# Modulated transformer block with Fourier and windowed-attention mixing and routed experts

A Trainium2 kernel in Tile, and a series of changes to it. Each change is traced through the code, then its result is given.

The kernel streams weight tiles through the `wp` ring, splits each one that feeds a matmul into a high and a low part on the Scalar and Vector engines, and accumulates three matmuls per product in PSUM. It runs an adaptive normalisation, a Fourier branch and a windowed attention branch, merges them with sigmoid gates, and adds the projected result to `x1`. During that projection it computes router logits in `plg`, preloads the first expert weights into `wxa`, and accumulates the last modulation row in `ada_state[3]`. The expert phase gathers tokens by rank with one-hot matmuls, runs four experts per `quad` from a ring of weight slots, and repeats in a runtime loop when an expert has more than 32 tokens. Tile tracks the reads and writes of each tile and orders the engines, while the left and right pool stacks decide which bytes are reused.

## The inputs

The reference program's inputs, by name, type and shape:

~~~text
x: float32 [1, 256, 2048]
c: float32 [1, 2048]
norm1_g: float32 [1, 2048]
norm2_g: float32 [1, 2048]
ada_w: float32 [1, 2048, 12288]
ada_b: float32 [1, 12288]
mix_in_w: float32 [1, 2048, 4096]
na_rpb: float32 [1, 16, 15, 31]
na_out_w: float32 [1, 1024, 2048]
fourier_out_w: float32 [1, 1024, 2048]
branch_gate_w: float32 [1, 2048, 4096]
branch_gate_b: float32 [1, 4096]
mix_out_w: float32 [1, 2048, 2048]
router_group_w: float32 [1, 2048, 4]
router_group_b: float32 [1, 4]
router_expert_w: float32 [1, 2048, 32]
router_expert_b: float32 [1, 32]
expert_w_gate: float32 [1, 32, 2048, 512]
expert_w_up: float32 [1, 32, 2048, 512]
expert_w_down: float32 [1, 32, 512, 2048]
final_g: float32 [2048]
~~~

## The kernel

This version passes the check below.

~~~python
from contextlib import ExitStack
import numpy as np
import concourse.bass as bass
import concourse.tile as tile
from concourse import mybir
F32 = mybir.dt.float32
F32R = mybir.dt.float32r
I32 = mybir.dt.int32
AF = mybir.ActivationFunctionType
OP = mybir.AluOpType
AX = mybir.AxisListType
P = 128
D = 2048
T = 256
KC = D // P
EPS = 1e-6
NEG = -1e30
NE = 32
CAP = 32
NQ = NE // 4
WIN = (0, 32, 96, 128)
C_ID, C_LT, C_ONE, C_IOTA, C_DESC, C_THR, C_END = 0, 128, 256, 384, 416, 448, 456
V_SH1, V_SC1, V_SH2, V_SC2, V_N1, V_N2, V_GB = 0, 16, 32, 48, 64, 80, 96
def const_table():
    t = np.zeros((P, C_END), np.float32)
    i = np.arange(P)
    t[:, C_ID:C_ID + P] = np.eye(P)
    t[:, C_LT:C_LT + P] = i[:, None] < i[None, :]
    t[:, C_ONE:C_ONE + P] = 1
    t[:, C_IOTA:C_IOTA + 32] = np.arange(32)
    t[:, C_DESC:C_DESC + 32] = 32 - np.arange(32)
    t[:, C_THR:C_THR + 8] = CAP * np.arange(8)
    return t
def dft_tables():
    n = np.arange(256)
    tok = (n % 4) * 64 + n // 4
    a = 2 * np.pi * ((n[:, None] * n[None, :]) % 256) / 256
    f = np.concatenate([np.cos(a)[:, :129], np.sin(a)[:, 1:128]], 1) / 16
    b = 2 * np.pi * ((tok[:, None] * tok[None, :]) % 256) / 256
    t = np.stack([f, np.cos(b) / 16, np.sin(b) / 16])
    t = t.reshape(3, 2, P, 256).transpose(2, 0, 1, 3)
    return np.ascontiguousarray(t.reshape(P, 3 * 512)).astype(np.float32)
def build(tc, A, out, dbg=None):
    nc = tc.nc
    PS = bass.MemoryType.PSUM
    dbg = dbg or {}
    def pool(name, side="left", bufs=1, space=None, **kw):
        es = ExitStack()
        if space is None:
            p = es.enter_context(tc.tile_pool(name=name, bufs=bufs, side=side, **kw))
        else:
            p = es.enter_context(tc.tile_pool(name=name, bufs=bufs, space=space, **kw))
        return p, es
    cp, _cp = pool("cp")
    r0, _r0 = pool("r0", "right")
    wp, _wp = pool("wp", "right", bufs=NW)
    acc, _acc = pool("acc", bufs=4, space=PS)
    att, _att = pool("att", space=PS)
    mp, _mp = pool("mp", bufs=2, space=PS)
    uid = [0]
    def nm(s):
        uid[0] += 1
        return f"{s}_{uid[0]}"
    def mps():
        return mp.tile([P, 512], F32, tag="m", name=nm("m"))
    def s4(shape, s, dt=F32):
        return r0.tile(shape, dt, tag="s4", bufs=6, name=nm(s))
    turn = [1]
    def a8(s, shape=(P, D), where=None):
        if where is None:
            turn[0] ^= 1
            where = turn[0]
        return r0.tile(list(shape), F32, tag=f"a8{where}", bufs=1, name=nm(s))
    def load(src):
        w = wp.tile([P, 1024], F32, tag="w", name=nm("w"))
        nc.sync.dma_start(w, src)
        return w
    def split(src, hi, lo):
        nc.scalar.copy(hi, src)
        nc.vector.tensor_tensor(lo, src, hi.bitcast(F32), op=OP.subtract)
    def split_w(w):
        hi, lo = s4([P, 1024], "hi", F32R), s4([P, 1024], "lo", F32R)
        split(w, hi, lo)
        return hi, lo
    def mm(ps, lhsT, rhs, start, stop):
        return nc.tensor.matmul(ps, lhsT, rhs, start=start, stop=stop, skip_group_check=True)
    def t_part(w, accs, hh, hl, kc0, first, last):
        hi, lo = split_w(w)
        for blk in range(4):
            ps = accs[blk // 2][:, blk % 2, :]
            for kj in range(2):
                kc = kc0 + kj
                c = slice(kj * 512 + blk * 128, kj * 512 + blk * 128 + 128)
                mm(ps, hi[:, c], hh(kc), first and kj == 0 and blk % 2 == 0, False)
                mm(ps, hi[:, c], hl(kc), False, False)
                mm(ps, lo[:, c], hh(kc), False, last and kj == 1)
    def n_part(w, accs, hh, hl, kc0, first, last):
        hi, lo = split_w(w)
        for tb in range(2):
            ps = accs[tb].rearrange("p a b -> p (a b)")
            t = slice(tb * P, tb * P + P)
            for kj in range(2):
                a, b = hh(kc0 + kj)[:, t], hl(kc0 + kj)[:, t]
                c = slice(kj * 512, kj * 512 + 512)
                mm(ps, a, hi[:, c], first and kj == 0, False)
                mm(ps, b, hi[:, c], False, False)
                mm(ps, a, lo[:, c], False, last and kj == 1)
    def acc_tiles():
        return [acc.tile([P, 2, 256], F32, tag="acc", name=nm("acc")) for _ in range(2)]
    def rstd_of(pl, ss, n):
        v, s, r, t = (pl.tile([P, n], F32, name=nm(x)) for x in ("rv", "rs", "rr", "rt"))
        nc.vector.tensor_scalar(v, ss, 1.0 / D, EPS, op0=OP.mult, op1=OP.add)
        nc.scalar.activation(s, v, AF.Sqrt)
        nc.vector.reciprocal(r, s)
        nc.vector.tensor_tensor(t, r, r, op=OP.mult)
        nc.vector.tensor_tensor(t, t, v, op=OP.mult)
        nc.vector.tensor_scalar(t, t, -0.5, 1.5, op0=OP.mult, op1=OP.add)
        nc.vector.tensor_tensor(r, r, t, op=OP.mult)
        return r
    def show(name, ap):
        if name in dbg:
            nc.sync.dma_start(dbg[name], ap)
    cst = cp.tile([P, C_END], F32, name="cst")
    c16 = cp.tile([16, P], F32, name="c16")
    vec = cp.tile([P, P], F32, name="vec")
    vecT = cp.tile([P, P], F32, name="vecT")
    condT = cp.tile([P, KC], F32, name="condT")
    wr = cp.tile([P, KC, 36], F32, name="wr")
    rb = cp.tile([1, 36], F32, name="rb")
    ident = cst[:, C_ID:C_ID + P]
    ones = cst[:, C_ONE:C_ONE + P]
    nc.scalar.dma_start(c16, A["c"])
    nc.scalar.dma_start(cst, A["cst"])
    nc.scalar.dma_start(vec, A["vec"])
    xt = [a8("xt") for _ in range(2)]
    for tb in range(2):
        nc.scalar.dma_start(xt[tb], A["x"][:, tb, :])
    nc.gpsimd.dma_start(wr, A["wr"])
    nc.gpsimd.dma_start(rb, A["rb"])
    ra, _ra = pool("ra", "right")
    rf, _rf = pool("rf", "right")
    mg, _mg = pool("mg")
    r1, _r1 = pool("r1")
    hh = r1.tile([P, KC, T], F32R, name="hh")
    hl = r1.tile([P, KC, T], F32R, name="hl")
    xp, _xp = pool("xp")
    condR = xp.tile([P, D], F32, name="condR")
    for i in range(2):
        crow = wp.tile([P, 1024], F32, tag="w", name=nm("crow"))
        nc.sync.dma_start(crow[0:1, :], A["c"].rearrange("a b -> (a b)")[None, 1024 * i:1024 * i + 1024])
        for j in range(2):
            ps = acc.tile([P, 512], F32, tag="acc", name=nm("pc"))
            mm(ps, ones[0:1, :], crow[0:1, 512 * j:512 * j + 512], True, True)
            nc.scalar.activation(condR[:, 1024 * i + 512 * j:1024 * i + 512 * j + 512], ps, AF.Silu)
    nc.scalar.activation(c16, c16, AF.Silu)
    pt = mps()
    nc.tensor.transpose(pt[:, :16], c16, ident[:16, :16])
    nc.vector.tensor_copy(condT, pt[:, :16])
    pt = mps()
    nc.tensor.transpose(pt[:, :P], vec, ident)
    nc.vector.tensor_copy(vecT, pt[:, :P])
    def hhf(kc):
        return hh[:, kc, :]
    def hlf(kc):
        return hl[:, kc, :]
    def dot(w, dst, kh):
        nc.vector.scalar_tensor_tensor(w, w, 1.0, condR[:, 1024 * kh:1024 * kh + 1024], op0=OP.mult, op1=OP.mult,
                                       accum_out=dst)
    def mac(a, w, kc, first):
        if first:
            nc.vector.tensor_scalar(a, w, condT[:, kc:kc + 1], None, op0=OP.mult)
        else:
            nc.vector.scalar_tensor_tensor(a, w, condT[:, kc:kc + 1], a, op0=OP.mult, op1=OP.add)
    def modulation(dst, parts, k, vs, vc, vn):
        bi = [vecT[:, v + k.start:v + k.stop] for v in (vs, vc, vn)]
        nc.vector.tensor_tensor(dst, parts[:, :, :, 0], parts[:, :, :, 1], op=OP.add)
        nc.vector.tensor_tensor(dst[:, 0], dst[:, 0], bi[0], op=OP.add)
        nc.vector.scalar_tensor_tensor(dst[:, 1], dst[:, 1], 1.0, bi[1], op0=OP.add, op1=OP.add)
        nc.vector.tensor_tensor(dst[:, 1], dst[:, 1], bi[2], op=OP.mult)
    ada1_q = [(pr, i, u, kh) for pr in range(8) for i in range(2) for u in range(2) for kh in range(2)]
    ada1_n = len(ada1_q)
    ada1_parts = {}
    def ada1_some(n):
        for _ in range(min(n, len(ada1_q))):
            pr, i, u, kh = ada1_q.pop(0)
            if (i, u, kh) == (0, 0, 0):
                ada1_parts[pr] = xp.tile([P, 2, 2, 2], F32, tag="ap", bufs=2, name=nm("ap"))
            dot(load(A["ada1"][u, 2 * pr + i, kh]), ada1_parts[pr][:, u, i, kh:kh + 1], kh)
            if (i, u, kh) == (1, 1, 1):
                h_pair(pr)
    def h_pair(pr):
        k = slice(2 * pr, 2 * pr + 2)
        ab = xp.tile([P, 2, 2], F32, tag="ab", bufs=2, name=nm("ab"))
        modulation(ab, ada1_parts.pop(pr), k, V_SH1, V_SC1, V_N1)
        hf = s4([P, 2, T], "hf")
        nc.vector.tensor_scalar(hf[:, 0, :], xT[:, 2 * pr, :], ab[:, 1, 0:1], ab[:, 0, 0:1], op0=OP.mult, op1=OP.add)
        nc.scalar.activation(hf[:, 1, :], xT[:, 2 * pr + 1, :], AF.Identity, bias=ab[:, 0, 1:2], scale=ab[:, 1, 1:2])
        split(hf, hh[:, k, :], hl[:, k, :])
    def col_sums(a, n):
        ps = mps()
        for j in range(4):
            mm(ps[32 * j:32 * j + 32, 0:n], ones[:, 0:32], a[:, n * j:n * j + n], True, True)
        t = s4([P, n], "cs")
        nc.scalar.copy(t, ps[:, 0:n])
        pt = mps()
        for i in range(n // P):
            nc.tensor.transpose(pt[:, P * i:P * i + P], t[:, P * i:P * i + P], ident)
        return pt[:, 0:n].rearrange("p (i j r) -> p j i r", j=4, r=32)[:, :, :, 0]
    ada_q = [(part, kc, hf) for part in (2, 1, 0, 3) for kc in range(KC) for hf in range(2)]
    ada_state, res = {}, {}
    def ada_cols(a, part):
        cs = col_sums(a, 512)
        d = cp.tile([P, 16], F32, name=nm("ab2"))
        nc.vector.tensor_copy(d.rearrange("p (j i) -> p j i", j=4), cs)
        if part == 1:
            nc.vector.tensor_tensor(d, d, vecT[:, V_SH2:V_SH2 + 16], op=OP.add)
        else:
            nc.vector.scalar_tensor_tensor(d, d, 1.0, vecT[:, V_SC2:V_SC2 + 16], op0=OP.add, op1=OP.add)
            nc.vector.tensor_tensor(d, d, vecT[:, V_N2:V_N2 + 16], op=OP.mult)
        return d
    def ada_rows(a, dst):
        for cb in range(4):
            pr = mps()
            mm(pr, ones, a[:, 512 * cb:512 * cb + 512], True, True)
            nc.scalar.copy(dst[:, 512 * cb:512 * cb + 512], pr)
        return dst
    def ada_load():
        part, kc, hf = ada_q.pop(0)
        if (kc, hf) == (0, 0):
            a = ada_state[part] = a8("ada")
            if part in (0, 3):
                nc.gpsimd.memset(a, 0.0)
                nc.gpsimd.dma_start(a[0:1, :], A["ada_b_row"][part // 3:part // 3 + 1, :])
        w = load(A["ada2"][part, kc, hf])
        def go():
            a = ada_state[part]
            mac(a[:, 1024 * hf:1024 * hf + 1024], w, kc, kc == 0 and part in (1, 2))
            if (kc, hf) == (KC - 1, 1):
                if part == 0:
                    res["g1"] = ada_rows(a, a8("g1r"))
                elif part in (1, 2):
                    res[part] = ada_cols(a, part)
        return go
    def ada_some(n):
        for _ in range(min(n, len(ada_q))):
            ada_load()()
    def section(kind, src, a, b, n, ada=1):
        acs = acc_tiles()
        f = t_part if kind == "t" else n_part
        for s in range(n):
            f(load(src[s]), acs, a, b, 2 * s, s == 0, s == n - 1)
            ada_some(ada)
        return acs
    qkv = {0: [ra.tile([P, 1024], F32, tag=t, name=nm(t)) for t in "qkv"]}
    us = [rf.tile([P, 1024], F32, name=nm("u")) for _ in range(2)]
    m = [mg.tile([P, 4, T], F32, tag="m", bufs=4, name=nm("m")) for _ in range(4)]
    first = [("t", A["mixw"][6], us[0], 1.0), ("t", A["mixw"][7], us[1], 1.0),
             ("t", A["mixw"][0], qkv[0][0], 0.125), ("t", A["mixw"][1], qkv[0][1], 1.0),
             ("n", A["mixw"][2], qkv[0][2], 1.0)]
    first += [("t", A["gatew"][4 + s], m[s].rearrange("p a b -> p (a b)"), 1.0) for s in range(4)]
    ss1 = xp.tile([P, 2], F32, name="ss1")
    xT = xp.tile([P, KC, T], F32, name="xT")
    xTv = xT.rearrange("p k t -> p (k t)")
    for tb in range(2):
        nc.scalar.activation(xTv[:, tb * D:tb * D + D], xt[tb], AF.Square, accum_out=ss1[:, tb:tb + 1])
    rs1 = rstd_of(xp, ss1, 2)
    for tb in range(2):
        nc.vector.tensor_scalar(xt[tb], xt[tb], rs1[:, tb:tb + 1], None, op0=OP.mult)
    for k2 in range(8):
        px = acc.tile([P, 512], F32, tag="acc", name=nm("px"))
        for i in range(2):
            for tb in range(2):
                kc = 2 * k2 + i
                nc.tensor.transpose(px[:, T * i + P * tb:T * i + P * tb + P], xt[tb][:, kc * P:kc * P + P], ident)
        pv = px.rearrange("p (a b) -> p a b", a=2)
        (nc.scalar.copy if k2 % 2 else nc.vector.tensor_copy)(xT[:, 2 * k2:2 * k2 + 2, :], pv)
    ada1_some(8)
    at_u, mp_u = att.tile([P, 2, 512], F32, tag="s", name="at_u"), [mps(), mps()]
    fixed = [[x.rearrange("p (a b) -> p a b", a=2) for x in v] for v in ((at_u[:, 0], at_u[:, 1]), mp_u)]
    count = 0
    for p in range(4):
        order = [(si, s) for s in range(2) for si in range(4)] + [(si, s) for si in range(4, 9) for s in range(2)]
        opened = {}
        for si, s in order:
            kind, src, dst, scale = first[si]
            if s == 0:
                opened[si] = fixed[si] if si < 2 else acc_tiles()
            acs = opened[si]
            st, en = (p == 0 or si > 1) and s == 0, (p == 3 or si > 1) and s == 1
            (t_part if kind == "t" else n_part)(load(src[2 * p + s]), acs, hhf, hlf, 4 * p + 2 * s, st, en)
            count += 1
            want = 8 + 2 * count if count <= 4 else 16 + (count - 4 + LEAD) * 16 // 18
            ada1_some(want - (ada1_n - len(ada1_q)))
            if not ada1_q:
                ada_some(1)
            if not en:
                continue
            for b in range(2):
                o = dst[:, 512 * b:512 * b + 512]
                i = acs[b].rearrange("p a b -> p (a b)")
                if p == 0 or si < 2:
                    nc.scalar.activation(o, i, AF.Copy, scale=scale)
                else:
                    nc.vector.scalar_tensor_tensor(o, i, scale, o, op0=OP.mult, op1=OP.add)
    _xp.close()
    def sig(dst, src, c):
        nc.scalar.activation(dst, src, AF.Sigmoid, bias=vecT[:, V_GB + c:V_GB + c + 1])
    for s in range(4):
        for blk in range(4):
            sig(m[s][:, blk, :], m[s][:, blk, :], 16 + 4 * s + blk)
    gp_, _gp = pool("gp")
    def gate_section(s):
        acs = section("t", A["gatew"][s], hhf, hlf, 8)
        g = gp_.tile([P, 4, T], F32, tag="g", bufs=3, name=nm("g"))
        for blk in range(4):
            sig(g[:, blk, :], acs[blk // 2][:, blk % 2, :], 4 * s + blk)
        return g
    yp, _yp = pool("yp")
    yfh = yp.tile([P, 8, T], F32R, tag="h", name="yfh")
    yfl = yp.tile([P, 8, T], F32R, tag="l", name="yfl")
    fh = rf.tile([P, 4, 2, 256], F32R, name="fh")
    fl = rf.tile([P, 4, 2, 256], F32R, name="fl")
    for i, c in ((0, 1024), (2, 512)):
        fr = wp.tile([P, 1024], F32, tag="w", name=nm("fr"))
        nc.sync.dma_start(fr[:, 0:c], A["dft"][:, 512 * i:512 * i + c])
        n = c // 512
        split(fr[:, 0:c].rearrange("p (a b c) -> p a b c", a=n, b=2), fh[:, i:i + n], fl[:, i:i + n])
    nc.vector.tensor_scalar(fh[:, 3], fh[:, 2].bitcast(F32), -1.0, None, op0=OP.mult)
    nc.vector.tensor_scalar(fl[:, 3], fl[:, 2].bitcast(F32), -1.0, None, op0=OP.mult)
    zh = rf.tile([P, 2, 258], F32R, name="zh")
    zl = rf.tile([P, 2, 258], F32R, name="zl")
    for z in (zh, zl):
        for c in (129, 257):
            nc.vector.memset(z[:, :, c:c + 1].bitcast(F32), 0.0)
    def three(ps, sh, sl, mh, ml, first, last):
        mm(ps, sh, mh, first, False)
        mm(ps, sh, ml, False, False)
        mm(ps, sl, mh, False, last)
    def fourier_group(g):
        uh = rf.tile([P, 2, T], F32R, tag="uh", bufs=1, name=nm("uh"))
        ul = rf.tile([P, 2, T], F32R, tag="ul", bufs=1, name=nm("ul"))
        split(us[g // 2][:, 512 * (g % 2):512 * (g % 2) + 512].rearrange("p (a b) -> p a b", a=2), uh, ul)
        pz = mps().rearrange("p (a b) -> p a b", a=2)
        for tb in range(2):
            t = slice(tb * P, tb * P + P)
            for kc in range(2):
                three(pz[:, tb, :], uh[:, kc, t], ul[:, kc, t], fh[:, 0, kc, :], fl[:, 0, kc, :], kc == 0, kc == 1)
        for a, b, o in ((0, 129, 0), (129, 256, 130)):
            split(pz[:, :, a:b], zh[:, :, o:o + b - a], zl[:, :, o:o + b - a])
        py = mps().rearrange("p (a b) -> p a b", a=2)
        for ch in range(2):
            c0 = slice(ch, ch + P)
            s0 = slice(129 + ch, 129 + ch + P)
            sn = 3 - ch
            for tb in range(2):
                three(py[:, ch, :], zh[:, tb, c0], zl[:, tb, c0], fh[:, 1, tb, :], fl[:, 1, tb, :], tb == 0, False)
                three(py[:, ch, :], zh[:, tb, s0], zl[:, tb, s0], fh[:, sn, tb, :], fl[:, sn, tb, :], False, tb == 1)
        split(py, yfh[:, 2 * g:2 * g + 2, :], yfl[:, 2 * g:2 * g + 2, :])
    for g in range(4):
        fourier_group(g)
    gna = [gate_section(0)]
    for s in range(4):
        acs = section("t", A["fow"][s], lambda k: yfh[:, k, :], lambda k: yfl[:, k, :], 4)
        for b in range(2):
            o = m[s][:, 2 * b:2 * b + 2, :]
            nc.vector.tensor_tensor(o, acs[b], o, op=OP.mult)
    _rf.close()
    ath = yp.tile([P, 8, T], F32R, tag="h", name="ath")
    atl = yp.tile([P, 8, T], F32R, tag="l", name="atl")
    rb_, _rb = pool("rb", "right")
    msk = rb_.tile([P, 2, P], F32, name="msk")
    nc.gpsimd.memset(msk, 0.0)
    def sel(b, j0, j1, sign, base):
        o = 64 * (b % 2)
        v = msk[o:o + 64, b // 2, 4 * j0:4 * j1].rearrange("p (j r) -> p j r", r=4)
        nc.gpsimd.affine_select(v, v, pattern=[[4 * sign, j1 - j0], [0, 4]], compare_op=OP.is_ge, fill=NEG,
                                base=base + 4 * sign * j0, channel_multiplier=-sign)
    sel(0, 0, 32, 1, 35)
    sel(0, 16, 32, -1, 28)
    for b in (1, 2):
        sel(b, 0, 32, 1, 3)
        sel(b, 0, 32, -1, 60)
    sel(3, 0, 16, 1, -29)
    sel(3, 0, 32, -1, 92)
    def qkv_section(half):
        q, k, v = qkv[half] = [ra.tile([P, 1024], F32, tag=t, name=nm(t)) for t in "qkv"]
        for i, (dst, kind) in enumerate(((q, "t"), (k, "t"), (v, "n"))):
            acs = section(kind, A["mixw"][3 * half + i], hhf, hlf, 8)
            for b in range(2):
                nc.scalar.activation(dst[:, 512 * b:512 * b + 512], acs[b].rearrange("p a b -> p (a b)"), AF.Copy,
                                     scale=0.125 if i == 0 else 1.0)
    def attention(half):
        q, k, v = qkv[half]
        q, k = (x.rearrange("p (a b) -> p a b", a=4) for x in (q, k))
        v = v.rearrange("p (a b) -> p a b", a=2)
        vw = rb_.tile([P, 2, 512], F32, tag="vw", name=nm("vw"))
        nc.scalar.dma_start(vw[0:96, 0, :], v[32:128, 0, :])
        nc.scalar.dma_start(vw[96:128, 0, :], v[0:32, 1, :])
        nc.scalar.dma_start(vw[0:32, 1, :], v[96:128, 0, :])
        nc.scalar.dma_start(vw[32:128, 1, :], v[0:96, 1, :])
        vwin = (v[:, 0, :], vw[:, 0, :], vw[:, 1, :], v[:, 1, :])
        for i in range(4):
            bt = rb_.tile([P, 2, 2, P], F32, tag="bias", bufs=2, name=nm("bias"))
            nc.sync.dma_start(bt, A["rpb"][4 * half + i])
            nc.gpsimd.tensor_tensor(bt, bt, msk[:, None, :, :].to_broadcast([P, 2, 2, P]), op=OP.add)
            sp = att.tile([P, 2, 512], F32, tag="s", name=nm("sp"))
            for b in range(4):
                for h in range(2):
                    mm(sp[64 * (b % 2):64 * (b % 2) + 64, h, P * (b // 2):P * (b // 2) + P],
                       q[64 * h:64 * h + 64, i, 64 * b:64 * b + 64],
                       k[64 * h:64 * h + 64, i, WIN[b]:WIN[b] + P], True, True)
            sb = rb_.tile([P, 4, P], F32, tag="sb", bufs=2, name=nm("sb"))
            nc.vector.tensor_tensor(sb.rearrange("p (h c) k -> p h (c k)", h=2), sp[:, :, 0:256],
                                    bt.rearrange("p h c k -> p h (c k)"), op=OP.add)
            st = rb_.tile([P, 12], F32, tag="st", bufs=2, name=nm("st"))
            nc.vector.tensor_reduce(st[:, 0:4], sb, axis=AX.X, op=OP.max, negate=True)
            for u in range(4):
                nc.scalar.activation(sb[:, u, :], sb[:, u, :], AF.Exp, bias=st[:, u:u + 1],
                                     accum_out=st[:, 4 + u:5 + u])
            nc.vector.reciprocal(st[:, 8:12], st[:, 4:8])
            nc.vector.tensor_tensor(sb, sb, st[:, 8:12, None].to_broadcast([P, 4, P]), op=OP.mult)
            pp = mps()
            for u in range(4):
                nc.tensor.transpose(pp[:, u * P:u * P + P], sb[:, u, :], ident)
            ptt = rb_.tile([P, 4, P], F32, tag="pt", bufs=2, name=nm("pt"))
            nc.scalar.copy(ptt, pp.rearrange("p (u k) -> p u k", u=4))
            po = mps()
            for b in range(4):
                for h in range(2):
                    mm(po[64 * h:64 * h + 64, 64 * b:64 * b + 64],
                       vwin[b][:, 64 * (2 * i + h):64 * (2 * i + h) + 64],
                       ptt[:, 2 * h + b // 2, 64 * (b % 2):64 * (b % 2) + 64], True, True)
            split(po[:, :T], ath[:, 4 * half + i, :], atl[:, 4 * half + i, :])
    attention(0)
    qkv_section(1)
    attention(1)
    gna.append(gate_section(1))
    gna.append(gate_section(2))
    _rb.close()
    _ra.close()
    mt, _mt = pool("mt", "right")
    mh, ml = [None] * 4, [None] * 4
    for s in range(4):
        g = gna[s]
        acs = section("t", A["now"][s], lambda k: ath[:, k, :], lambda k: atl[:, k, :], 4)
        for b in range(2):
            nc.vector.tensor_tensor(g[:, 2 * b:2 * b + 2, :], acs[b], g[:, 2 * b:2 * b + 2, :], op=OP.mult)
        nc.gpsimd.tensor_tensor(g, m[s], g, op=OP.add)
        for dst, t in ((mh, "mh"), (ml, "ml")):
            dst[s] = mt.tile([P, 4, T], F32R, name=nm(t))
        split(g, mh[s], ml[s])
        if s == 0:
            gna.append(gate_section(3))
    _yp.close()
    _gp.close()
    _r1.close()
    _mg.close()
    def mhf(kc):
        return mh[kc // 4][:, kc % 4, :]
    def mlf(kc):
        return ml[kc // 4][:, kc % 4, :]
    x1p, _x1p = pool("x1p")
    x1 = x1p.tile([P, 2, D], F32, name="x1")
    nc.sync.dma_start(x1, A["x"])
    rt, _rt = pool("rt")
    wxa, _wxa = pool("wxa", reuse_waits="tile")
    early = [wxa.tile([P, 4096], F32, tag=f"w{i}", bufs=1, name=nm("w")) for i in range(NA)]
    quarters = [(i, j) for i in range(NA) for j in range(4)]
    def early_some(n):
        for i, j in quarters[:n]:
            nc.sync.dma_start(early[i][:, 1024 * j:1024 * j + 1024], A["exw"][0, i, :, 1024 * j:1024 * j + 1024])
        del quarters[:n]
    ada_some(max(0, len(ada_q) - 2 * KC))
    A2, B2 = res[2], res[1]
    pc = mps()
    for kc in range(KC):
        mm(pc[0:1, 0:36], B2[:, kc:kc + 1], wr[:, kc, :], kc == 0, kc == KC - 1)
    wra = wr
    nc.vector.tensor_tensor(wra, wr, A2[:, :, None].to_broadcast([P, KC, 36]), op=OP.mult)
    crow = rt.tile([1, 36], F32, name="crow")
    nc.vector.tensor_tensor(crow, pc[0:1, 0:36], rb, op=OP.add)
    pc = mps()
    mm(pc[:, 0:36], ones[0:1, :], crow, True, True)
    cbr = rt.tile([P, 36], F32, name="cbr")
    nc.vector.tensor_copy(cbr, pc[:, 0:36])
    plg = att.tile([P, 512], F32, tag="s", name="plg")
    ss2 = rt.tile([P, 2, 4], F32, name="ss2")
    g1r = res["g1"]
    warm = rt.tile([P, 1], F32, name="warm")
    def residual(cb, acs):
        c = slice(512 * cb, 512 * cb + 512)
        for tb in range(2):
            tmp = s4([P, 512], "t")
            nc.vector.tensor_tensor(tmp, acs[tb].rearrange("p a b -> p (a b)"), g1r[:, c], op=OP.mult)
            nc.vector.tensor_tensor(x1[:, tb, c], x1[:, tb, c], tmp, op=OP.add)
            if cb == 3 and tb:
                nc.vector.scalar_tensor_tensor(tmp, x1[:, tb, c], 1.0, x1[:, tb, c], op0=OP.mult, op1=OP.mult,
                                               accum_out=ss2[:, tb, cb:cb + 1])
            else:
                nc.scalar.activation(tmp, x1[:, tb, c], AF.Square, accum_out=ss2[:, tb, cb:cb + 1])
    def router_part(cb):
        px = [mps() for _ in range(2)]
        for tb in range(2):
            for pr in range(2):
                for i in range(2):
                    kc = 4 * cb + 2 * pr + i
                    nc.tensor.transpose(px[pr][:, T * i + P * tb:T * i + P * tb + P],
                                        x1[:, tb, kc * P:kc * P + P], ident)
        for pr in range(2):
            xt2 = s4([P, 2, T], "x1t")
            nc.scalar.copy(xt2, px[pr].rearrange("p (a b) -> p a b", a=2))
            for i in range(2):
                kc = 4 * cb + 2 * pr + i
                for tb in range(2):
                    mm(plg[:, 36 * tb:36 * tb + 36], xt2[:, i, tb * P:tb * P + P], wra[:, kc, :],
                       kc == 0 and tb == 0, kc == KC - 1)
    with tc.manual_schedule(engines={nc.sync.engine}):
        for cb in range(4):
            acs = acc_tiles()
            for s in range(8):
                n_part(load(A["mow"][cb, s]), acs, mhf, mlf, 2 * s, s == 0, s == 7)
                i = 8 * cb + s
                early_some(max(0, i - 5) * 4 * NA // 26 - max(0, i - 6) * 4 * NA // 26)
                ada_some((i + 1) * PACE // 32 - i * PACE // 32)
                if s == 4 and cb:
                    router_part(cb - 1)
                if s == 4 and cb == 1:
                    nc.scalar.activation(warm, ones[:, 0:1], AF.Sqrt)
            if cb == 3:
                late = [ada_load() for _ in range(len(ada_q))]
            residual(cb, acs)
    router_part(3)
    show("x1", x1)
    _mt.close()
    _wp.close()
    rt, _rt2 = pool("rt2", reuse_waits="tile")
    wxb, _wxb = pool("wxb", reuse_waits="tile")
    wx4, _wx4 = pool("wx4", "right", reuse_waits="tile")
    sst = rt.tile([P, 2], F32, name="sst")
    nc.vector.tensor_reduce(sst, ss2, axis=AX.X, op=OP.add)
    rs2 = rstd_of(rt, sst, 2)
    lg = rt.tile([P, 2, 36], F32, name="lg")
    for tb in range(2):
        nc.vector.scalar_tensor_tensor(lg[:, tb, :], plg[:, 36 * tb:36 * tb + 36], rs2[:, tb:tb + 1], cbr,
                                       op0=OP.mult, op1=OP.add)
    show("lg", lg)
    el = lg[:, :, 0:32].rearrange("p t (g e) -> p t g e", g=4)
    gl = lg[:, :, 32:36]
    desc = cst[:, C_DESC:C_DESC + 32]
    def sm(shape, s):
        return rt.tile([P] + shape, F32, name=nm(s))
    def onehot(v, n, k):
        mx, eq, d, mi = sm([n], "mx"), sm([n, k], "eq"), sm([n, k], "dd"), sm([n], "mi")
        nc.vector.tensor_reduce(mx, v, axis=AX.X, op=OP.max)
        nc.vector.tensor_tensor(eq, v, mx[:, :, None].to_broadcast([P, n, k]), op=OP.is_equal)
        nc.vector.tensor_tensor(d, eq, desc[:, None, 0:k].to_broadcast([P, n, k]), op=OP.mult)
        nc.vector.tensor_reduce(mi, d, axis=AX.X, op=OP.max)
        nc.vector.tensor_tensor(eq, d, mi[:, :, None].to_broadcast([P, n, k]), op=OP.is_equal)
        return eq, mx
    gh, gm = onehot(gl, 2, 4)
    ge, gsum, gp = sm([2, 4], "ge"), sm([2], "gs"), sm([2], "gp")
    off, e1, e2 = sm([2, 4], "off"), sm([2, 32], "e1"), sm([2, 32], "e2")
    nc.vector.tensor_scalar(off, gh, -NEG, NEG, op0=OP.mult, op1=OP.add)
    nc.vector.tensor_tensor(e1.rearrange("p t (g e) -> p t g e", g=4), el,
                            off[:, :, :, None].to_broadcast([P, 2, 4, 8]), op=OP.add)
    h1, m1 = onehot(e1, 2, 32)
    nc.vector.scalar_tensor_tensor(e2, h1, 3 * NEG, e1, op0=OP.mult, op1=OP.add)
    h2, m2 = onehot(e2, 2, 32)
    ma, wt, wt2 = sm([2, 32], "ma"), sm([2, 32], "wt"), sm([2, 32], "wt2")
    nc.vector.tensor_tensor(ma, h1, h2, op=OP.add)
    prk = mps()
    mm(prk[:, 0:32], cst[:, C_LT:C_LT + P], ma[:, 0, :], True, True)
    mm(prk[:, 32:64], ones, ma[:, 0, :], True, False)
    mm(prk[:, 32:64], cst[:, C_LT:C_LT + P], ma[:, 1, :], False, True)
    rk, rkl = sm([2, 32], "rk"), sm([2, 32], "rkl")
    nc.vector.scalar_tensor_tensor(rk, prk[:, 0:64].rearrange("p (t e) -> p t e", t=2), 1.0, ma,
                                   op0=OP.add, op1=OP.mult)
    nc.vector.tensor_scalar(rk, rk, -1.0, None, op0=OP.add)
    nc.gpsimd.tensor_copy(rkl, rk)
    pcn = mps()
    mm(pcn[0:1, 0:32], ones[:, 0:1], ma[:, 0, :], True, False)
    mm(pcn[0:1, 0:32], ones[:, 0:1], ma[:, 1, :], False, True)
    cn = rt.tile([1, 48], F32, name="cn")
    nc.vector.tensor_copy(cn[:, 16:48], pcn[0:1, 0:32])
    _mp.close()
    _att.close()
    _acc.close()
    pe, _pe = pool("pe", space=PS)
    def slot(i):
        p = wxa if i < NA else wxb if i < NX else wx4
        return p.tile([P, 4096], F32, tag=f"w{i}", bufs=1, name=nm("w"))
    def ring(order, once=(), eng=nc.sync, there=()):
        todo, there = list(order) + list(once), list(there)
        def get(src, parts=1):
            if not todo:
                todo.extend(order)
            i = todo.pop(0)
            w = there.pop(0) if there else None
            if w is None:
                w = slot(i)
                n = 4096 // parts
                for i in range(parts):
                    eng.dma_start(w[:, n * i:n * i + n], src[:, n * i:n * i + n])
            return [w[:, 512 * j:512 * j + 512] for j in range(8)]
        return get
    ring_get = ring(range(NX), [NX], there=early)
    loop_get = ring([NX - 1], eng=nc.gpsimd)
    def gather(q, rank, where=None):
        es = slice(4 * q, 4 * q + 4)
        gt = rt.tile([P, 2, 2, P], F32, tag=f"gt{where}", bufs=1, name=nm("gt"))
        gr, gw = gt[:, 0], gt[:, 1]
        for tb in range(2):
            o = gw[:, tb].rearrange("p (e s) -> p e s", e=4)
            nc.vector.tensor_tensor(o, rank[:, tb, es, None].to_broadcast([P, 4, CAP]),
                                    cst[:, None, C_IOTA:C_IOTA + CAP].to_broadcast([P, 4, CAP]), op=OP.is_equal)
            nc.vector.tensor_scalar(gr[:, tb], gw[:, tb], rs2[:, tb:tb + 1], None, op0=OP.mult)
        hq = a8("hq", (P, KC, P), where)
        for k4 in range(4):
            ph = pe.tile([P, 4, P], F32, tag="ph", bufs=2, name=nm("ph"))
            for i in range(4):
                kc = 4 * k4 + i
                for tb in range(2):
                    mm(ph[:, i, :], x1[:, tb, kc * P:kc * P + P], gr[:, tb], tb == 0, tb == 1)
                if i % 2:
                    last_evict[0] = nc.vector.tensor_scalar(hq[:, kc, :], ph[:, i, :], A2[:, kc:kc + 1], B2[:, kc:kc + 1],
                                            op0=OP.mult, op1=OP.add)
                else:
                    nc.scalar.activation(hq[:, kc, :], ph[:, i, :], AF.Identity, bias=B2[:, kc:kc + 1],
                                         scale=A2[:, kc:kc + 1])
        return hq, gw
    def quad(q, hq, gw, base, get, tail=None):
        es = slice(4 * q, 4 * q + 4)
        for tb in range(2):
            o = gw[:, tb].rearrange("p (e s) -> p e s", e=4)
            nc.vector.tensor_tensor(o, o, wt[:, tb, es, None].to_broadcast([P, 4, CAP]), op=OP.mult)
        pt = pe.tile([P, 512], F32, tag="pt", bufs=1, name=nm("pt"))
        for tb in range(2):
            nc.tensor.transpose(pt[:, tb * P:tb * P + P], gw[:, tb], ident)
        gwt = s4([P, T], "gwt")
        nc.vector.tensor_copy(gwt, pt[:, 0:T])
        pg = pe.tile([P, 512], F32, tag="pg", bufs=1, name=nm("pg"))
        pu = pe.tile([P, 512], F32, tag="pu", bufs=1, name=nm("pu"))
        for s in range(KC):
            w = get(A["exw"][q, s])
            for u, ps in ((0, pg), (1, pu)):
                for j in range(4):
                    mm(ps[32 * j:32 * j + 32, :], hq[:, s, 32 * j:32 * j + 32], w[4 * u + j], s == 0, s == KC - 1)
        if base is x1:
            gate2()
            _wx4.close()
            ac, es_ac = pool("ac", "right")
            late_x2.append((ac.tile([P, 2, D], F32, name="x2"), es_ac))
        x2 = late_x2[0][0]
        base = base if base is x1 else x2
        at_ = s4([P, 2, 512], "act")
        nc.scalar.activation(at_[:, 0], pg, AF.Silu)
        if tail is not None:
            nc.scalar.activation(warm, at_[:, 0, 0:1], AF.Sqrt, bias=1.0, scale=0.0)
        nc.vector.tensor_tensor(at_[:, 1], at_[:, 0], pu, op=OP.mult)
        pt = pe.tile([P, 512], F32, tag="pt", bufs=1, name=nm("pt"))
        for kc in range(4):
            nc.tensor.transpose(pt[:, kc * P:kc * P + P], at_[:, 1, kc * P:kc * P + P], ident)
        aT = s4([P, 512], "aT")
        nc.scalar.copy(aT, pt)
        for cb in range(4):
            pd = pe.tile([P, 512], F32, tag="pd", bufs=2, name=nm("pd"))
            for k2 in range(2):
                w = get(A["exw"][q, KC + 2 * cb + k2], 4 if tail is not None and cb == 3 and k2 else 1)
                for kc in (2 * k2, 2 * k2 + 1):
                    for j in range(4):
                        mm(pd[32 * j:32 * j + 32, :], aT[:, kc * P + 32 * j:kc * P + 32 * j + 32],
                           w[4 * (kc % 2) + j], kc == 0, kc == 3)
            yb = s4([P, 512], "yb")
            n = 512 if tail is None or cb < 3 else 256
            for i in range(512 // n):
                l, c = slice(n * i, n * i + n), slice(512 * cb + n * i, 512 * cb + n * i + n)
                nc.vector.tensor_tensor(yb[:, l], pd[:, l], g2r[:, c], op=OP.mult)
                for tb in range(2):
                    if tail is None:
                        po = pe.tile([P, 512], F32, tag="po", bufs=1, name=nm("po"))
                    else:
                        po = pe.tile([P, 512], F32, tag="ph", bufs=2, name=nm("po"))
                    mm(po[:, 0:n], gwt[:, tb * P:tb * P + P], yb[:, l], True, True)
                    nc.vector.tensor_tensor(x2[:, tb, c], base[:, tb, c], po[:, 0:n], op=OP.add)
                    if tail is not None:
                        tail(x2, tb, cb + i, c, cb < 3)
    late_x2, last_evict = [], [None]
    hg = gather(0, rk, 1)
    behind, first_evict = ExitStack(), last_evict[0]
    behind.enter_context(tc.issue_after(last_evict[0].ins))
    for go in late:
        go()
    nc.vector.tensor_tensor(ge, gl, gm[:, :, None].to_broadcast([P, 2, 4]), op=OP.subtract)
    nc.scalar.activation(ge, ge, AF.Exp)
    nc.vector.tensor_reduce(gsum, ge, axis=AX.X, op=OP.add)
    nc.vector.reciprocal(gp, gsum)
    w1, w2, ex = sm([2], "w1"), sm([2], "w2"), sm([2], "ex")
    nc.vector.tensor_tensor(ex, m2, m1, op=OP.subtract)
    nc.scalar.activation(ex, ex, AF.Exp)
    nc.vector.tensor_scalar(w1, ex, 1.0, None, op0=OP.add)
    nc.vector.reciprocal(w1, w1)
    nc.vector.tensor_tensor(w1, w1, gp, op=OP.mult)
    nc.vector.tensor_tensor(w2, w1, ex, op=OP.mult)
    nc.vector.tensor_tensor(wt, h1, w1[:, :, None].to_broadcast([P, 2, 32]), op=OP.mult)
    nc.vector.tensor_tensor(wt2, h2, w2[:, :, None].to_broadcast([P, 2, 32]), op=OP.mult)
    nc.vector.tensor_tensor(wt, wt, wt2, op=OP.add)
    show("wt", wt)
    g2r = rt.tile([P, D], F32, name="g2r")
    def gate2():
        for cb in range(4):
            pr = pe.tile([P, 512], F32, tag="po", bufs=1, name=nm("pr"))
            tc.keep_in_program_order(mm(pr, ones, ada_state[3][:, 512 * cb:512 * cb + 512], True, True))
            nc.scalar.copy(g2r[:, 512 * cb:512 * cb + 512], pr)
    nc.gpsimd.tensor_copy(rkl, rk)
    nri = rt.tile([1, 1], I32, name="nri")
    nc.vector.tensor_reduce(cn[:, 0:1], cn[:, 16:48], axis=AX.X, op=OP.max)
    nc.vector.tensor_scalar(cn[:, 2:10], cst[0:1, C_THR:C_THR + 8], cn[:, 0:1], None, op0=OP.is_lt)
    nc.vector.tensor_reduce(cn[:, 1:2], cn[:, 2:10], axis=AX.X, op=OP.add)
    nc.vector.tensor_copy(nri, cn[:, 1:2])
    show("rk", rk)
    behind.close()
    for q in range(NQ - 1):
        if q == NQ - 2:
            last_ring = ring(range(NX - 1))
        quad(q, *hg, x1 if q == 0 else None, ring_get if q < NQ - 2 else last_ring)
        with tc.issue_after(first_evict.ins) if q == 0 else ExitStack():
            hg = gather(q + 1, rk, q % 2)
    ahead = [last_ring(A["exw"][NQ - 1, i]) for i in range(NX - 1)]
    def last_get(src, parts=1):
        return ahead.pop(0) if ahead else last_ring(src, parts)
    nr = nc.values_load(nri[0:1, 0:1], min_val=1, max_val=8)
    with tc.If(nr > 1, preferred_fallthrough_block=False):
        with tc.For_i(1, nr) as _:
            nc.vector.tensor_scalar(rkl, rkl, -float(CAP), None, op0=OP.add)
            for q in range(NQ):
                quad(q, *gather(q, rkl, 1), None, loop_get)
    fg = slot(NX - 1)
    for j in range(2):
        fgr = s4([P, 1024], "fgr")
        nc.scalar.dma_start(fgr[0:1, :], A["fg"][:, 1024 * j:1024 * j + 1024])
        for i in range(2):
            pr = pe.tile([P, 512], F32, tag="po", bufs=1, name=nm("pr"))
            mm(pr, ones[0:1, :], fgr[0:1, 512 * i:512 * i + 512], True, True)
            nc.scalar.copy(fg[:, 1024 * j + 512 * i:1024 * j + 512 * i + 512], pr)
    ss3 = rt.tile([P, 2, 5], F32, name="ss3")
    def tail(x2, tb, i, c, gain):
        n = c.stop - c.start
        nc.scalar.activation(s4([P, 512], "sq")[:, 0:n], x2[:, tb, c], AF.Square, accum_out=ss3[:, tb, i:i + 1])
        if gain:
            nc.gpsimd.tensor_tensor(x2[:, tb, c], x2[:, tb, c], fg[:, c], op=OP.mult)
    quad(NQ - 1, *hg, None, last_get, tail)
    x2, _ac = late_x2[0]
    sst = rt.tile([P, 2], F32, name="sst3")
    nc.vector.tensor_reduce(sst, ss3, axis=AX.X, op=OP.add)
    rs3 = rstd_of(rt, sst, 2)
    def scaled(e, tb, c):
        if e is nc.scalar:
            e.activation(x2[:, tb, c], x2[:, tb, c], AF.Copy, scale=rs3[:, tb:tb + 1])
        elif c.start < 1536:
            e.tensor_scalar(x2[:, tb, c], x2[:, tb, c], rs3[:, tb:tb + 1], None, op0=OP.mult)
        else:
            e.scalar_tensor_tensor(x2[:, tb, c], x2[:, tb, c], rs3[:, tb:tb + 1], fg[:, c], op0=OP.mult, op1=OP.mult)
    c0, c1, c2 = slice(0, 1024), slice(1024, 1536), slice(1536, D)
    scaled(nc.vector, 1, c0)
    nc.sync.dma_start(out[:, 1, c0], x2[:, 1, c0])
    scaled(nc.scalar, 0, c0)
    nc.sync.dma_start(out[:, 0, c0], x2[:, 0, c0])
    scaled(nc.vector, 1, c1)
    scaled(nc.vector, 1, c2)
    nc.sync.dma_start(out[:, 1, 1024:D], x2[:, 1, 1024:D])
    scaled(nc.scalar, 0, c1)
    scaled(nc.vector, 0, c2)
    nc.sync.dma_start(out[:, 0, 1024:D], x2[:, 0, 1024:D])
    for e in (_pe, _ac, _wxb, _rt2, _wxa, _rt, _x1p, _r0, _cp):
        e.close()
NW, NX, NA = 8, 7, 5
LEAD, PACE = 3, 14
def arrays_of(inp):
    g = {k: np.asarray(v) for k, v in inp.items()}
    a = {}
    c = np.ascontiguousarray
    x = g["x"][0].reshape(4, 64, D).transpose(1, 0, 2).reshape(2, P, D)
    a["x"] = c(x.transpose(1, 0, 2))
    a["c"] = c(g["c"].reshape(16, P))
    a["cst"] = const_table()
    a["dft"] = dft_tables()
    ada = g["ada_w"][0]
    a["ada1"] = c(ada[:, :2 * D].reshape(2, 1024, 2, 16, P).transpose(2, 3, 0, 4, 1))
    a["ada2"] = c(ada[:, 2 * D:].reshape(16, P, 4, 2, 1024).transpose(2, 0, 3, 1, 4))
    ab = g["ada_b"][0].reshape(6, 16, P)
    a["vec"] = c(np.concatenate([ab[0], ab[1], ab[3], ab[4], g["norm1_g"][0].reshape(16, P),
                                 g["norm2_g"][0].reshape(16, P), g["branch_gate_b"][0].reshape(32, P)]))
    a["ada_b_row"] = c(ab.reshape(6, D)[[2, 5]])
    def sections(w):
        k, n = w.shape
        return c(w.reshape(k // 256, 2, P, n // 512, 512).transpose(3, 0, 2, 1, 4).reshape(n // 512, k // 256, P, 1024))
    s = sections(g["mix_in_w"][0])
    a["mixw"] = c(s[[0, 2, 4, 1, 3, 5, 6, 7]])
    a["gatew"] = sections(g["branch_gate_w"][0])
    a["now"] = sections(g["na_out_w"][0])
    f = g["fourier_out_w"][0].reshape(4, 2, P, D)
    a["fow"] = sections(np.stack([f[:, 0], f[:, 1, ::-1]], 1).reshape(1024, D))
    a["mow"] = sections(g["mix_out_w"][0])
    a["wr"] = c(np.concatenate([g["router_expert_w"][0], g["router_group_w"][0]], 1)
                .reshape(16, P, 36).transpose(1, 0, 2))
    a["rb"] = c(np.concatenate([g["router_expert_b"][0], g["router_group_b"][0]])[None])
    rpb = np.concatenate([g["na_rpb"][0], np.zeros((16, 15, 1), np.float32)], 2)
    b, cc, r = (v.reshape(-1) for v in np.meshgrid(np.arange(4), np.arange(16), np.arange(4), indexing="ij"))
    j, kr = (v.reshape(-1) for v in np.meshgrid(np.arange(32), np.arange(4), indexing="ij"))
    off = np.array([15, 7, 7, -1])[b]
    dc = j[None, :] - cc[:, None] + off[:, None]
    dc = np.where((dc >= 0) & (dc <= 30), dc, 31)
    dr = kr[None, :] - r[:, None] + 7
    t = rpb[:, dr, dc].reshape(8, 2, 2, P, P)
    a["rpb"] = c(t.transpose(0, 3, 1, 2, 4))
    eg = g["expert_w_gate"][0].reshape(8, 4, 16, P, 512)
    eu = g["expert_w_up"][0].reshape(8, 4, 16, P, 512)
    ed = g["expert_w_down"][0].reshape(8, 4, 4, P, 4, 512)
    gu = np.stack([eg, eu], 3).transpose(0, 2, 4, 3, 1, 5).reshape(8, 16, P, 4096)
    dn = ed.reshape(8, 4, 2, 2, P, 4, 512).transpose(0, 5, 2, 4, 3, 1, 6).reshape(8, 8, P, 4096)
    a["exw"] = c(np.concatenate([gu, dn], 1))
    a["fg"] = c(g["final_g"][None])
    return a
def kernel(**inputs):
    import concourse.bacc as bacc
    from concourse.bass_utils import run_bass_kernel_spmd
    nc = bacc.Bacc("TRN2", target_bir_lowering=False, num_devices=1)
    arrays = arrays_of(inputs)
    aps = {k: nc.dram_tensor(k, v.shape, F32, kind="ExternalInput").ap() for k, v in arrays.items()}
    out = nc.dram_tensor("out", (P, 2, D), F32, kind="ExternalOutput").ap()
    with tile.TileContext(nc, schedule_with_timeline_sim=True) as tc:
        build(tc, aps, out)
    r = run_bass_kernel_spmd(nc, [arrays], core_ids=[0]).results[0]["out"]
    return np.ascontiguousarray(r.transpose(1, 0, 2).reshape(64, 4, D).transpose(1, 0, 2).reshape(1, T, D))
~~~

## The check

Each version is built for the chip and then run in the instruction-level simulator with its race detector on. The run must end, and the outputs must be finite and agree with the reference within bounds. A version can fail by a data race (a PSUM bank conflict among them), a semaphore race, a deadlock, NaN or inf, wrong values, a read of memory that it has not written, or a refusal by the build. The simulator fills memory that was never written with NaN and refuses most reads of bytes that still belong to an earlier tile. Tile gives a tile its slot at its first write; tiles of one tag take their slots in the order in which the code first writes them, while other ready work may be reordered; a deadlock over slots is found when the kernel is built.

## Change 1, to the kernel above

~~~diff
--- before.py
+++ after.py
@@ -19,7 +19,7 @@
 CAP = 32
 NQ = NE // 4
 WIN = (0, 32, 96, 128)
-C_ID, C_LT, C_ONE, C_IOTA, C_DESC, C_THR, C_END = 0, 128, 256, 384, 416, 448, 456
+C_ID, C_LT, C_ONE, C_SELR, C_IOTA, C_DESC, C_THR, C_END = 0, 128, 256, 384, 420, 452, 484, 492
 V_SH1, V_SC1, V_SH2, V_SC2, V_N1, V_N2, V_GB = 0, 16, 32, 48, 64, 80, 96
 def const_table():
     t = np.zeros((P, C_END), np.float32)
@@ -27,6 +27,8 @@
     t[:, C_ID:C_ID + P] = np.eye(P)
     t[:, C_LT:C_LT + P] = i[:, None] < i[None, :]
     t[:, C_ONE:C_ONE + P] = 1
+    for j in range(2):
+        t[64 * j + np.arange(36), C_SELR + np.arange(36)] = 1
     t[:, C_IOTA:C_IOTA + 32] = np.arange(32)
     t[:, C_DESC:C_DESC + 32] = 32 - np.arange(32)
     t[:, C_THR:C_THR + 8] = CAP * np.arange(8)
@@ -493,27 +495,20 @@
             tmp = s4([P, 512], "t")
             nc.vector.tensor_tensor(tmp, acs[tb].rearrange("p a b -> p (a b)"), g1r[:, c], op=OP.mult)
             nc.vector.tensor_tensor(x1[:, tb, c], x1[:, tb, c], tmp, op=OP.add)
-            if cb == 3 and tb:
-                nc.vector.scalar_tensor_tensor(tmp, x1[:, tb, c], 1.0, x1[:, tb, c], op0=OP.mult, op1=OP.mult,
-                                               accum_out=ss2[:, tb, cb:cb + 1])
-            else:
-                nc.scalar.activation(tmp, x1[:, tb, c], AF.Square, accum_out=ss2[:, tb, cb:cb + 1])
+            nc.scalar.activation(tmp, x1[:, tb, c], AF.Square, accum_out=ss2[:, tb, cb:cb + 1])
     def router_part(cb):
-        px = [mps() for _ in range(2)]
-        for tb in range(2):
-            for pr in range(2):
-                for i in range(2):
-                    kc = 4 * cb + 2 * pr + i
-                    nc.tensor.transpose(px[pr][:, T * i + P * tb:T * i + P * tb + P],
-                                        x1[:, tb, kc * P:kc * P + P], ident)
         for pr in range(2):
-            xt2 = s4([P, 2, T], "x1t")
-            nc.scalar.copy(xt2, px[pr].rearrange("p (a b) -> p a b", a=2))
+            px = mps()
             for i in range(2):
                 kc = 4 * cb + 2 * pr + i
                 for tb in range(2):
-                    mm(plg[:, 36 * tb:36 * tb + 36], xt2[:, i, tb * P:tb * P + P], wra[:, kc, :],
-                       kc == 0 and tb == 0, kc == KC - 1)
+                    nc.tensor.transpose(px[:, T * i + P * tb:T * i + P * tb + P],
+                                        x1[:, tb, kc * P:kc * P + P], ident)
+            xt2 = s4([P, 2, T], "x1t")
+            nc.scalar.copy(xt2, px.rearrange("p (a b) -> p a b", a=2))
+            for i in range(2):
+                kc = 4 * cb + 2 * pr + i
+                mm(plg[64 * i:64 * i + 36, 0:T], wra[:, kc, :], xt2[:, i, :], kc < 2, kc >= KC - 2)
     with tc.manual_schedule(engines={nc.sync.engine}):
         for cb in range(4):
             acs = acc_tiles()
@@ -533,15 +528,22 @@
     show("x1", x1)
     _mt.close()
     _wp.close()
-    rt, _rt2 = pool("rt2", reuse_waits="tile")
     wxb, _wxb = pool("wxb", reuse_waits="tile")
+    rt, _rt2 = pool("rt2", "right")
     wx4, _wx4 = pool("wx4", "right", reuse_waits="tile")
+    lgs = rt.tile([P, T], F32, name="lgs")
+    nc.gpsimd.memset(lgs, 0.0)
+    for i in range(2):
+        nc.vector.tensor_copy(lgs[64 * i:64 * i + 36, :], plg[64 * i:64 * i + 36, 0:T])
     sst = rt.tile([P, 2], F32, name="sst")
     nc.vector.tensor_reduce(sst, ss2, axis=AX.X, op=OP.add)
     rs2 = rstd_of(rt, sst, 2)
+    pl = mps()
+    for tb in range(2):
+        mm(pl[:, 36 * tb:36 * tb + 36], lgs[:, tb * P:tb * P + P], cst[:, C_SELR:C_SELR + 36], True, True)
     lg = rt.tile([P, 2, 36], F32, name="lg")
     for tb in range(2):
-        nc.vector.scalar_tensor_tensor(lg[:, tb, :], plg[:, 36 * tb:36 * tb + 36], rs2[:, tb:tb + 1], cbr,
+        nc.vector.scalar_tensor_tensor(lg[:, tb, :], pl[:, 36 * tb:36 * tb + 36], rs2[:, tb:tb + 1], cbr,
                                        op0=OP.mult, op1=OP.add)
     show("lg", lg)
     el = lg[:, :, 0:32].rearrange("p t (g e) -> p t g e", g=4)
@@ -559,6 +561,7 @@
         return eq, mx
     gh, gm = onehot(gl, 2, 4)
     ge, gsum, gp = sm([2, 4], "ge"), sm([2], "gs"), sm([2], "gp")
+    nc.vector.tensor_tensor(ge, gl, gm[:, :, None].to_broadcast([P, 2, 4]), op=OP.subtract)
     off, e1, e2 = sm([2, 4], "off"), sm([2, 32], "e1"), sm([2, 32], "e2")
     nc.vector.tensor_scalar(off, gh, -NEG, NEG, op0=OP.mult, op1=OP.add)
     nc.vector.tensor_tensor(e1.rearrange("p t (g e) -> p t g e", g=4), el,
@@ -622,7 +625,7 @@
                 for tb in range(2):
                     mm(ph[:, i, :], x1[:, tb, kc * P:kc * P + P], gr[:, tb], tb == 0, tb == 1)
                 if i % 2:
-                    last_evict[0] = nc.vector.tensor_scalar(hq[:, kc, :], ph[:, i, :], A2[:, kc:kc + 1], B2[:, kc:kc + 1],
+                    nc.vector.tensor_scalar(hq[:, kc, :], ph[:, i, :], A2[:, kc:kc + 1], B2[:, kc:kc + 1],
                                             op0=OP.mult, op1=OP.add)
                 else:
                     nc.scalar.activation(hq[:, kc, :], ph[:, i, :], AF.Identity, bias=B2[:, kc:kc + 1],
@@ -684,13 +687,10 @@
                     nc.vector.tensor_tensor(x2[:, tb, c], base[:, tb, c], po[:, 0:n], op=OP.add)
                     if tail is not None:
                         tail(x2, tb, cb + i, c, cb < 3)
-    late_x2, last_evict = [], [None]
+    late_x2 = []
     hg = gather(0, rk, 1)
-    behind, first_evict = ExitStack(), last_evict[0]
-    behind.enter_context(tc.issue_after(last_evict[0].ins))
     for go in late:
         go()
-    nc.vector.tensor_tensor(ge, gl, gm[:, :, None].to_broadcast([P, 2, 4]), op=OP.subtract)
     nc.scalar.activation(ge, ge, AF.Exp)
     nc.vector.tensor_reduce(gsum, ge, axis=AX.X, op=OP.add)
     nc.vector.reciprocal(gp, gsum)
@@ -718,13 +718,11 @@
     nc.vector.tensor_reduce(cn[:, 1:2], cn[:, 2:10], axis=AX.X, op=OP.add)
     nc.vector.tensor_copy(nri, cn[:, 1:2])
     show("rk", rk)
-    behind.close()
     for q in range(NQ - 1):
         if q == NQ - 2:
             last_ring = ring(range(NX - 1))
         quad(q, *hg, x1 if q == 0 else None, ring_get if q < NQ - 2 else last_ring)
-        with tc.issue_after(first_evict.ins) if q == 0 else ExitStack():
-            hg = gather(q + 1, rk, q % 2)
+        hg = gather(q + 1, rk, q % 2)
     ahead = [last_ring(A["exw"][NQ - 1, i]) for i in range(NX - 1)]
     def last_get(src, parts=1):
         return ahead.pop(0) if ahead else last_ring(src, parts)
@@ -771,7 +769,7 @@
     scaled(nc.scalar, 0, c1)
     scaled(nc.vector, 0, c2)
     nc.sync.dma_start(out[:, 0, 1024:D], x2[:, 0, 1024:D])
-    for e in (_pe, _ac, _wxb, _rt2, _wxa, _rt, _x1p, _r0, _cp):
+    for e in (_pe, _ac, _rt2, _wxb, _wxa, _rt, _x1p, _r0, _cp):
         e.close()
 NW, NX, NA = 8, 7, 5
 LEAD, PACE = 3, 14
~~~

The router now accumulates transposed logits in two partition halves of `plg`, copies them to `lgs` and recombines them through `C_SELR`, while `rt2` moves to the right side and the `issue_after` edges go. Two things are to be checked: whether the deferred `late` reads of `wp` tiles end before `rt2` tiles take those bytes, and whether each row of `lgs` that the recombining matmul contracts holds a logit or zero.

`wp` stands on the right stack directly after `r0`. After `_wp.close()` the pool `rt2` opens at that place, so `lgs`, `rs2`, `lg` and `gt1` lie on bytes of `w` slots. Of 128 `ada_q` entries, 18 go in the `first` loop, 88 in the sections and 14 by `PACE`, so `late` keeps 8 loads for 8 slots. A slot is released only after its `mac`, although that is traced after `gather(0, rk, 1)`. A `mac` reads `w`, `condT` and `ada_state[3]`, none of them in `rt2`, and no edge now holds it behind the gather. The 8 reads can run first, and `rt2` writes wait for them.

In `plg`, even `kc` writes partitions 0–35 and odd `kc` 64–99, and `kc < 2` starts each half once. The Trainium skill's page "PSUM — Partial Sum Buffer" says that a starting matmul clears written-bits only in the quadrants it writes, so the halves are independent. `memset` zeroes all 128 rows of `lgs`, the copies fill 36 rows twice, and `C_SELR` adds row `c` to row `64 + c`. Every contracted row holds a partial logit or zero.

Verdict: it passes the check.

Result: the version passed the check.

## Change 2, on top of change 1

~~~diff
--- before.py
+++ after.py
@@ -509,21 +509,20 @@
             for i in range(2):
                 kc = 4 * cb + 2 * pr + i
                 mm(plg[64 * i:64 * i + 36, 0:T], wra[:, kc, :], xt2[:, i, :], kc < 2, kc >= KC - 2)
-    with tc.manual_schedule(engines={nc.sync.engine}):
-        for cb in range(4):
-            acs = acc_tiles()
-            for s in range(8):
-                n_part(load(A["mow"][cb, s]), acs, mhf, mlf, 2 * s, s == 0, s == 7)
-                i = 8 * cb + s
-                early_some(max(0, i - 5) * 4 * NA // 26 - max(0, i - 6) * 4 * NA // 26)
-                ada_some((i + 1) * PACE // 32 - i * PACE // 32)
-                if s == 4 and cb:
-                    router_part(cb - 1)
-                if s == 4 and cb == 1:
-                    nc.scalar.activation(warm, ones[:, 0:1], AF.Sqrt)
-            if cb == 3:
-                late = [ada_load() for _ in range(len(ada_q))]
-            residual(cb, acs)
+    for cb in range(4):
+        acs = acc_tiles()
+        for s in range(8):
+            n_part(load(A["mow"][cb, s]), acs, mhf, mlf, 2 * s, s == 0, s == 7)
+            i = 8 * cb + s
+            early_some((i + 1) * 4 * NA // 32 - i * 4 * NA // 32)
+            ada_some((i + 1) * PACE // 32 - i * PACE // 32)
+            if s == 4 and cb:
+                router_part(cb - 1)
+            if s == 4 and cb == 1:
+                nc.scalar.activation(warm, ones[:, 0:1], AF.Sqrt)
+        if cb == 3:
+            late = [ada_load() for _ in range(len(ada_q))]
+        residual(cb, acs)
     router_part(3)
     show("x1", x1)
     _mt.close()
@@ -649,7 +648,6 @@
                 for j in range(4):
                     mm(ps[32 * j:32 * j + 32, :], hq[:, s, 32 * j:32 * j + 32], w[4 * u + j], s == 0, s == KC - 1)
         if base is x1:
-            gate2()
             _wx4.close()
             ac, es_ac = pool("ac", "right")
             late_x2.append((ac.tile([P, 2, D], F32, name="x2"), es_ac))
@@ -706,11 +704,10 @@
     nc.vector.tensor_tensor(wt, wt, wt2, op=OP.add)
     show("wt", wt)
     g2r = rt.tile([P, D], F32, name="g2r")
-    def gate2():
-        for cb in range(4):
-            pr = pe.tile([P, 512], F32, tag="po", bufs=1, name=nm("pr"))
-            tc.keep_in_program_order(mm(pr, ones, ada_state[3][:, 512 * cb:512 * cb + 512], True, True))
-            nc.scalar.copy(g2r[:, 512 * cb:512 * cb + 512], pr)
+    for cb in range(4):
+        pr = pe.tile([P, 512], F32, tag="po", bufs=1, name=nm("pr"))
+        mm(pr, ones, ada_state[3][:, 512 * cb:512 * cb + 512], True, True)
+        nc.scalar.copy(g2r[:, 512 * cb:512 * cb + 512], pr)
     nc.gpsimd.tensor_copy(rkl, rk)
     nri = rt.tile([1, 1], I32, name="nri")
     nc.vector.tensor_reduce(cn[:, 0:1], cn[:, 16:48], axis=AX.X, op=OP.max)
~~~

The change drops `manual_schedule` around the `mow` loop, spreads the `early_some` loads over all 32 steps, and emits the `g2r` matmuls before the first `quad` instead of inside it. Two things are to be checked: whether the loads of `w`, `early` and `late` can all obtain their slots in some order, and whether `ada_state[3]` is complete when read and stays intact until `g2r` is built.

In the `mow` loop the tag `w` serves 32 weight loads, 14 `ada_some` loads and 8 `late` loads from 8 slots. A weight tile is freed by its `split`, an `ada_some` tile by its `mac`; neither waits for a later load. The 8 `late` tiles may hold all slots, because nothing after them asks `wp` for one. Their `mac` calls read `w`, `condT` and `ada_state[3]` only, so `rt2`, on `wp`'s bytes, can wait for them without a circle. The new `early_some` counts telescope to 20, which is five tiles of four quarters; each of `w0` to `w4` is requested once here, on bytes whose former readers are all traced earlier.

`ada_state[3]` gets 32 `mac` writes: 10 before the loop, 14 in it and 8 in `for go in late:`. That line precedes the four `g2r` matmuls, so they read the finished sum. The `a8` turns place `g1r` under `a81` and `ada_state[3]` under `a80`. `gather(0, rk, 1)` takes `a81`; the next user of `a80` is the gather after `quad(0)`, whose first write waits for those four matmuls.

Verdict: it passes the check.

Result: the version passed the check.

## Change 3, on top of change 2

~~~diff
--- before.py
+++ after.py
@@ -768,7 +768,7 @@
     nc.sync.dma_start(out[:, 0, 1024:D], x2[:, 0, 1024:D])
     for e in (_pe, _ac, _rt2, _wxb, _wxa, _rt, _x1p, _r0, _cp):
         e.close()
-NW, NX, NA = 8, 7, 5
+NW, NX, NA = 9, 7, 5
 LEAD, PACE = 3, 14
 def arrays_of(inp):
     g = {k: np.asarray(v) for k, v in inp.items()}
~~~

The change raises `NW` from 8 to 9, so pool `wp` holds nine `w` slots of 1024 floats per partition. Two things are to be checked: whether `wp` fits in a partition beside every set of pools open with it, including `r0`, `mt`, `x1p` and `wxa`, and whether pools that later take `wp`'s bytes write them only after the `late` reads.

`wxa` is opened before `_mt.close()` and `_wp.close()`, so it must lie beside `cp`, `x1p` and `rt` on the left and `r0`, `wp` and `mt` on the right. Per partition, `r0` takes six `s4` slots of 4 KiB and two `a8` slots of 8 KiB, 40 KiB. `wp` now takes nine slots of 4 KiB, 36 KiB. `mt` takes eight tiles of 4 KiB, 32 KiB; `x1` takes 16 KiB, `cp` about 6 KiB and `rt` about 0.3 KiB. Together that is just over 130 KiB.

The Trainium skill's page "SBUF — State Buffer" gives about 208 usable KiB per partition, so under 78 KiB remain. `wxa` has `NA` = 5 tags of `[P, 4096]` floats, 16 KiB each, 80 KiB. The earlier set with `rf`, `mg`, `r1`, `gp` and `yp` sums to about 202 KiB and fits.

For reuse, the 8 `late` `mac` calls read `w`, `condT` and `ada_state[3]` and need no tile of `rt2`, so that order would hold. The build never gets that far, since `wxa` has no place.

Verdict: the build refuses it.

Result: the version was refused by the build.

~~~text
ValueError: Not enough space for pool "wxa" with 80 kb per partition, max_allocated=0 in MemoryType.SB. There was 77.4375 kb per partition left
  Pool allocated at kernel.py:52
  line 827, in kernel: build(tc, aps, out)
  line 770, in build: e.close()
~~~

## Change 4, on top of change 1

~~~diff
--- before.py
+++ after.py
@@ -538,12 +538,9 @@
     sst = rt.tile([P, 2], F32, name="sst")
     nc.vector.tensor_reduce(sst, ss2, axis=AX.X, op=OP.add)
     rs2 = rstd_of(rt, sst, 2)
-    pl = mps()
-    for tb in range(2):
-        mm(pl[:, 36 * tb:36 * tb + 36], lgs[:, tb * P:tb * P + P], cst[:, C_SELR:C_SELR + 36], True, True)
     lg = rt.tile([P, 2, 36], F32, name="lg")
     for tb in range(2):
-        nc.vector.scalar_tensor_tensor(lg[:, tb, :], pl[:, 36 * tb:36 * tb + 36], rs2[:, tb:tb + 1], cbr,
+        nc.vector.scalar_tensor_tensor(lg[:, tb, :], plg[:, 36 * tb:36 * tb + 36], rs2[:, tb:tb + 1], cbr,
                                        op0=OP.mult, op1=OP.add)
     show("lg", lg)
     el = lg[:, :, 0:32].rearrange("p t (g e) -> p t g e", g=4)
~~~

The change removes the `pl` matmuls through `C_SELR` and lets `lg` read `plg[:, 36 * tb:36 * tb + 36]` directly. Two things are to be checked: whether `plg` holds tokens in its partitions and finished logits in those columns as `lg` expects, and whether every partition of `plg` that this read covers has been written.

`router_part` writes `plg[64 * i:64 * i + 36, 0:T]`, so the 36 logits lie on partitions and the 256 tokens on columns. The half at partition 0 sums the even `kc`, the half at 64 the odd `kc`. `lg` wants tokens on partitions and, in 36 columns per `tb`, the sum of all 16 chunks. The written bytes therefore carry the wrong orientation and only half sums, which is a fault of values.

The new read at `tb` = 0 covers all 128 partitions in columns 0–35. The matmuls wrote partitions 0–35 and 64–99, so partitions 36–63 and 100–127 of `plg` have no write at all. `att` has one slot for tag `s`, and the previous tile in it is the last `sp` of `attention(1)`. Its rows `64 * (b % 2)` onward cover all 128 partitions, and for `h` = 0 its columns cover 0–255.

In those 56 partitions the bytes thus still belong to `sp`. The first `scalar_tensor_tensor` into `lg` reads them, and the simulator refuses that read before any wrong logit could reach the outputs.

Verdict: it reads memory that it has not written, or goes out of bounds.

Result: the version read memory that it had not written, or went out of bounds.

~~~text
RuntimeError: Attempt to read data for psum tensor plg_6322 (id: 146) accessed memory that's potentially conflicting with
  - sp_705_4843 (line 408, 
~~~

## Change 5, to the kernel above

~~~diff
--- before.py
+++ after.py
@@ -718,7 +718,6 @@
     nc.vector.tensor_reduce(cn[:, 1:2], cn[:, 2:10], axis=AX.X, op=OP.add)
     nc.vector.tensor_copy(nri, cn[:, 1:2])
     show("rk", rk)
-    behind.close()
     for q in range(NQ - 1):
         if q == NQ - 2:
             last_ring = ring(range(NX - 1))
~~~

The change removes `behind.close()`, so the `issue_after` block entered after `gather(0, rk, 1)` stays open over the rest of `build`. Two things are to be checked: whether instructions traced inside `tc.If` and `tc.For_i` may carry an edge to the evict instruction outside them, and whether the added edges on that instruction's engine leave an order in which every tile gets its slot.

`behind.enter_context(tc.issue_after(last_evict[0].ins))` takes one instruction: the Vector `tensor_scalar` for `kc` = 15 of `gather(0, rk, 1)`. Later gathers reassign `last_evict[0]`, but the entered block keeps its target. That instruction is traced outside and before `tc.If` and `tc.For_i`. The edge is NoSync and on the same engine, so a body instruction gains no wait that each trip would need to satisfy again.

The edges run from later instructions to this one, so a circle needs the evict to wait for something traced later, through a slot. Its `hq` slot `a81` was held by `g1r`, last read in `residual`. `pe` takes banks of `mp`, `att` and `acc`, whose readers precede their `close()`. `rt2`, under 17 KiB, stands directly after `wxa`; `wxa` was open beside the 32 KiB `mt`, so `rt2` ends within `mt`'s bytes and never reaches `wp`. The matmuls reading `mt` are all earlier. The evict waits for no `late` `mac` and no `quad`, so every tile can still get its slot.

Verdict: it passes the check.

Result: the version passed the check.
